# A change to a kernel

A Trainium2 kernel in raw Bass. Each change is traced through the code before it is run; then its result is given, and at the end why.

## The inputs

From the reference program:

~~~python
D_MODEL = 1024
BATCH = 1
SEQ = 256
DEPTH = 2
DEC_BATCH = 8
DEC_SEQ = 4
PAST_LEN = 2048
PAGE_SIZE = 128
RET_HEADS = 4
RET_DK = 64
RET_DV = 128
ML_HEADS = 4
ML_DH = 128
CONV_W = 4
RW_HEADS = 8
RW_DH = 64
RW_LORA_W = 64
RW_LORA_A = 64
RW_LORA_G = 128
RET_W = RET_HEADS * RET_DV
ML_W = ML_HEADS * ML_DH
RW_W = RW_HEADS * RW_DH
BRANCH_W = RET_W
N_BRANCH = 3
RW_COLS = 3 * RW_W + RW_LORA_W + RW_LORA_A + RW_LORA_G
IN_SPLITS = (RET_HEADS * RET_DK, RET_HEADS * RET_DK, RET_W, RET_W,
             ML_W, ML_W, ML_HEADS, ML_HEADS, ML_W,
             RW_COLS, N_BRANCH * D_MODEL)
RW_SPLITS = (RW_W, RW_W, RW_W, RW_LORA_W, RW_LORA_A, RW_LORA_G)
N_IN = sum(IN_SPLITS)
D_FF = 2816
N_EXPERTS = 8
TOP_K = 2
D_FF_EXPERT = 1408
N_DENSE = (DEPTH + 1) // 2
N_MOE = DEPTH // 2
CHUNK = 128
NORM_EPS = 1e-6
GN_EPS = 1e-5
RW_GN_EPS = 64e-5
ROPE_BASE = 10000.0
RW_DECAY_SCALE = 0.606531
kernel_name = 'hybrid_retention_mlstm_rwkv7_moe_step'
~~~

The reference program's inputs, by name, type and shape:

~~~text
x_prompt: float32 [1, 256, 1024]
x_sample: float32 [8, 4, 1024]
state_ret: float32 [2, 8, 4, 64, 128]
state_mlstm_C: float32 [2, 8, 4, 128, 128]
state_mlstm_n: float32 [2, 8, 4, 128]
state_mlstm_m: float32 [2, 8, 4]
state_mlstm_conv: float32 [2, 8, 3, 512]
state_rwkv: float32 [2, 8, 8, 64, 64]
state_rwkv_shift: float32 [2, 8, 1792]
norm_mix: float32 [2, 1024]
w_in: float32 [2, 1024, 7944]
ret_gn: float32 [2, 512]
ml_conv_w: float32 [2, 4, 512]
ml_conv_b: float32 [2, 512]
ml_wq: float32 [2, 4, 128, 128]
ml_wk: float32 [2, 4, 128, 128]
ml_bi: float32 [2, 4]
ml_bf: float32 [2, 4]
ml_gn: float32 [2, 512]
ml_skip: float32 [2, 512]
rw_mu: float32 [2, 1792]
rw_w0: float32 [2, 512]
rw_w2: float32 [2, 64, 512]
rw_a0: float32 [2, 512]
rw_a2: float32 [2, 64, 512]
rw_g2: float32 [2, 128, 512]
rw_kk: float32 [2, 512]
rw_ka: float32 [2, 512]
rw_rk: float32 [2, 512]
rw_gn_w: float32 [2, 512]
rw_gn_b: float32 [2, 512]
w_branch: float32 [2, 3, 512, 1024]
w_out: float32 [2, 1024, 1024]
norm_ffn: float32 [2, 1024]
ffn_w_gate: float32 [1, 1024, 2816]
ffn_w_up: float32 [1, 1024, 2816]
ffn_w_down: float32 [1, 2816, 1024]
moe_router: float32 [1, 1024, 8]
moe_w_gate: float32 [1, 8, 1024, 1408]
moe_w_up: float32 [1, 8, 1024, 1408]
moe_w_down: float32 [1, 8, 1408, 1024]
final_norm: float32 [1024]
~~~

## The kernel

This version passes the check below. Parts that the changes do not touch are left out, as marked.

~~~python
from contextlib import ExitStack
import concourse.bass as bass
import numpy as np
from concourse import mybir
F32 = mybir.dt.float32
ACT = mybir.ActivationFunctionType
ALU = mybir.AluOpType
AX_X = mybir.AxisListType.X
P = 128
DEPTH = 2
D = 1024
KT = D // P
TP, SB, ST = 256, 8, 4
# ... lines 14 to 32 left out
NC = TP // CH + 1
# ... lines 34 to 36 left out
RING = 4
# ... lines 38 to 41 left out
LEVELS = (2, 4, 8, 16, 32)
VEC = {}
_at = 0
for _n, _w in (("norm_mix", 8), ("norm_ffn", 8), ("ret_gn", 4), ("conv_w", 16), ("conv_b", 4), ("ml_gn", 4),
               ("ml_skip", 4), ("mu", 14), ("w0", 4), ("a0", 4), ("kk", 4), ("ka", 4), ("rk", 4), ("gn_w", 4),
               ("gn_b", 4), ("final", 8)):
    VEC[_n] = _at
    _at += _w
NVEC = _at
LW = {}
_at = 0
for _n, _w in (("if", KT * 8), ("wq", 512), ("wk", 512), ("lora", 512), ("g2", 512), ("router", KT * NE)):
    LW[_n] = _at
    _at += _w
# ... lines 56 to 69 stand in the diff
    def put(name, a):
        a = np.asarray(a, np.float32)
        c[:a.shape[0], CON[name]:CON[name] + a.shape[1]] = a
    put("ident", np.eye(P))
    put("ones", np.ones((P, P)))
    half = DK // 2
    other = r // DK * DK + (r % DK + half) % DK
    put("swap", (other[:, None] == r[None, :]))
    put("cent128", np.eye(P) - 1.0 / P)
    same = (r[:, None] // DK == r[None, :] // DK)
    put("cent64", np.eye(P) - same / DK)
    put("ones64", same)
    pos = np.concatenate([np.arange(TP), np.tile(PAST + np.arange(ST), SB)]).astype(np.float32)
    inv = (10000.0 ** (-np.arange(half, dtype=np.float64) / half)).astype(np.float32)
# ... lines 84 to 97 left out
    for name, ok in (("p", np.ones((CH, CH), bool)), ("s", blk)):
# ... lines 99 to 114 left out
    put("bmask", r[:, None] // ST == np.arange(SB)[None, :])
    put("bmask2", (r % CH)[:, None] // ST == np.arange(SB)[None, :])
    put("sel", np.repeat(np.eye(8), P, 1))
    put("eps", np.tile([NORM_EPS, GN_EPS, RW_GN_EPS], (P, 1)))
# ... lines 119 to 130 left out
for _n, _w in (("tri", 128), ("iota", MAXB * MB), ("iotac", MAXB), ("first", PLAN_N), ("more", (MAXB - 1) * NE),
               ("rank", MAXEXTRA * (MAXB - 1) * NE), ("expert", MAXEXTRA * (MAXB - 1) * NE),
               ("block", MAXEXTRA * (MAXB - 1) * NE)):
    PC[_n] = _at
    _at += _w
# ... lines 136 to 163 left out
    def __init__(self, sem, per_layer=1):
        self.sem, self.per = sem, per_layer
# ... lines 166 to 169 left out
        self.sem, self.whole, self.offset = whole.sem, whole, offset
    def __call__(self, layer, k=1):
        return self.whole(layer, self.offset + k)
class Turns:
    def __init__(self):
        self.turn, self.used = 0, [0] * RING
    def take(self):
        s = self.turn % RING
# ... lines 178 to 183 left out
    def loop(self, i, turns, padded=0):
        inner = Turns()
        inner.turn = self.turn
        per = [0] * RING
        for k in range(turns):
            per[(self.turn + k) % RING] += 1
        inner.used = [self.used[s] + i * per[s] for s in range(RING)]
        return inner
    def after(self, passes, turns, padded=0):
        for k in range(turns):
            self.used[(self.turn + k) % RING] += passes
        self.turn += passes * (turns + padded)
GROUPS = ([("mx", j) for j in range(4)] + [("mi", 0), ("mf", 0)] + [("mv", j) for j in range(6)] +
          [("rq", j) for j in range(2)] + [("rk", j) for j in range(2)] + [("rv", j) for j in range(6)] +
          [("mo", j) for j in range(4)] + [("rg", j) for j in range(4)] + [("zrw", j) for j in range(ZT)])
# ... lines 199 to 205 stand in the diff
    first = 0
    for name, n in PLACES:
        if name == place:
            return [u for u in range(NEARLY_DONE) if first < PRODUCTS * u + product <= first + n]
        first += n
    return []
def through(kind):
    return 1 + max(n for n, g in enumerate(GROUPS) if g[0] == kind)
def piece_of(kind, j):
    if kind in ("mi", "mf"):
        return None, 0, False
    if kind in ("mv", "rv"):
        return j // 3, j % 3, j % 3 == 2
# ... lines 219 to 222 left out
def build(nc, a, o):
    with ExitStack() as ctx:
        def sb(name, shape):
            return ctx.enter_context(nc.sbuf_tensor(name, shape, F32))
        def sig(name, per_layer=1):
            return Signal(ctx.enter_context(nc.semaphore(name)), per_layer)
# ... lines 229 to 231 left out
        ring = sb("ring", [P, RING, SLOT])
        lw = sb("lw", [P, NLW])
        vec = sb("vec", [P, DEPTH, NVEC])
        con = sb("con", [P, NCON])
# ... lines 236 to 261 left out
        def C(name, w, rows=P, off=0):
            return con[0:rows, CON[name] + off:CON[name] + off + w]
        def V(l, name, j=0):
            return vec[:, l, VEC[name] + j:VEC[name] + j + 1]
# ... lines 266 to 339 left out
        pick_out = at(13272, T)
        yg = at(13560, D)
        comb, posb = at(14600, NE, T), at(16904, NE, T)
        pcon = at(19208, NPC)
        lg, top, gt, eq, cum, ex, posn = (at(20100 + 24 * k, 3, NE) for k in range(7))
        cnt, cnt2 = at(20270, 3), at(20274, 3)
        crow, prow = at(20300, T), at(20600, T)
        slots_n = (MAXB - 1) * NE
        need, rank = at(20900, slots_n), at(20916, slots_n)
        hits, hits2 = at(20940, MAXEXTRA, slots_n), at(21020, MAXEXTRA, slots_n)
        draft = at(21100, PLAN_N)
        plan = ctx.enter_context(nc.sbuf_tensor("plan", [1, PLAN_N], mybir.dt.int32))
        def PCON(name, w, rows=P, off=0):
# ... lines 353 to 359 stand in the diff
        nm_sq, nm_ms, nm_root, nm_xn = sig("nm_sq", 8), sig("nm_ms"), sig("nm_root"), sig("nm_xn", 8)
        proj, evac = sig("proj", NPROJ), sig("evac", NG)
        pads = sig("pads")
        conv_acc, xc_ok = sig("conv_acc"), sig("xc_ok")
        gate_v, gate_s = sig("gate_rows_vector", 2), sig("gate_rows_scalar", 3)
        u_abs, lf_ok = Part(gate_v, 0), Part(gate_v, 1)
        u_exp, gr_ok, er_ok = Part(gate_s, 0), Part(gate_s, 1), Part(gate_s, 2)
        ml_col, ml_colv = sig("ml_col"), sig("ml_colv")
        mqk_p, mqk_e, kdec_ok = sig("mqk_p", 11), sig("mqk_e", 11), sig("kdec_ok")
        ml_bc, ml_wl, ml_ex, ml_pw = sig("ml_bc", 4), sig("ml_wl", 4), sig("ml_ex", 4), sig("ml_pw", 4)
        ml_s = sig("ml_scores", 4)
        ml_nd, ml_ad, ml_h = sig("ml_nd", 4), sig("ml_ad", 4), sig("ml_h", 4)
        ml_cp, ml_cpe, ml_kb, ml_sc, ml_sca = sig("ml_cp"), sig("ml_cpe"), sig("ml_kb", 8), sig("ml_sc", 8), sig("ml_sca", 8)
# ... lines 373 to 392 left out
        w_cx, w_cxe, w_ct = sig("w_cx"), sig("w_cxe"), sig("w_ct")
# ... lines 394 to 404 left out
        ga_p, ga_a, ga_d = sig("gather_p"), sig("gather_a"), sig("gather_d")
        do_p, yg_a, yg_d = sig("down_p"), sig("yg_a"), sig("yg_d")
        sc_p, sc_e = sig("scatter_p"), sig("scatter_e")
        ETURNS, EPAD = FT + DSL, -(FT + DSL) % RING
        CREDIT_H, CREDIT_Y = 3, 2
        TOK = ((0, P), (P, P), (TP, TS))
        block = ctx.enter_context(nc.Block())
        @block.sync
        def _(sp):
            turns = Turns()
            def load(turns, src, width):
                s, n = turns.take()
                if not isinstance(n, int) or n > 0:
# ... lines 418 to 434 stand in the diff
                        slab = a["mix"][l, bass.ds(j * 4 + (len(EARLY) + k), 1), :, 0:12 * P]
                        load(inner, slab.rearrange("a p n -> p (a n)"), 12 * P)
                turns.after(len(UNITS) // 4, 4)
                for k in range(4):
                    load(turns, a["mix"][l, len(EARLY) + len(UNITS) + k], SLOT)
                if l == 0:
                    with sp.Fori(0, NDENSE) as e:
                        inner = turns.loop(e, FT + KT, 1)
                        for f in range(FT):
                            load(inner, a["gu"][bass.ds(e * FT + f, 1)].rearrange("a p n -> p (a n)"), SLOT)
                        for d in range(KT):
                            load(inner, a["down"][bass.ds(e * KT + d, 1)].rearrange("a p n -> p (a n)"), FT * P)
                    turns.after(NDENSE, FT + KT, 1)
# ... lines 448 to 455 left out
                sp.wait_ge(*rw_y(l))
                sp.dma_start(pcon, a["pcon"]).then_inc(ld_con.sem, 16)
                expert(0, 0)
                sp.wait_ge(*plan_ok(0))
                npass = sp.value_load(plan[0:1, PLAN_N - 1:PLAN_N], min_val=NE, max_val=NE + MAXEXTRA)
                with sp.Fori(1, npass) as i:
                    expert(i, sp.value_load(plan[0:1, bass.ds(i, 1)], min_val=0, max_val=NE - 1))
            sp.wait_ge(*nm_xn(2 * DEPTH, KT))
            sp.dma_start(o["y"], xn[:, :, :]).then_inc(st_y.sem, 16)
            sp.wait_ge(st_y.sem, 16)
        @block.tensor
        def _(pe):
# ... lines 468 to 473 left out
            def norm(n):
                for k in range(KT):
                    pe.wait_ge(*nm_sq(n, k + 1))
                    last = mm(ps[:, 0, 0:T], C("ones", P), norm_sq[:, k, :], start=(k == 0), stop=(k == KT - 1))
                last.then_inc(nm_ms.sem, 1)
            current = [None, None]
            def groups(l, first, end):
                for n in range(first, end):
# ... lines 482 to 485 left out
                    if kind in ("mi", "mf"):
                        if kind == "mi":
                            pe.wait_ge(ld_lw.sem, 16 * (l + 1))
                        off = LW["if"] + (4 if kind == "mf" else 0)
                        for k in range(KT):
                            last = mm(bank[0:NH, 0:T], lw[:, off + 8 * k:off + 8 * k + 4], xn[:, k, :],
# ... lines 492 to 494 left out
                    tokens = kind in ("mv", "rv")
# ... lines 496 to 499 left out
                    for k in range(KT):
                        if tokens:
# ... lines 502 to 506 left out
                                pe.wait_ge(*nm_xn(2 * l, k + 1))
                            w0 = 256 * k + P * part
                            last = mm(bank[:, 0:T], ring[:, s, w0:w0 + P], xn[:, k, :],
                                      start=(k == 0), stop=(k == KT - 1))
                    if is_last:
                        last.then_inc(slot_fr[s].sem, 1)
                    else:
                        last.then_inc(proj.sem, 1)
            def head_norm(q, src, sq, centre, ones):
                for j in range(4):
                    last = mm(ps[:, 4 + j, 0:T], centre, src[:, j, :], start=True, stop=True)
                    last.then_inc(hn_c.sem, 1)
                for j in range(4):
                    pe.wait_ge(hn_s.sem, 4 * q + j + 1)
# ... lines 521 to 526 stand in the diff
                        last = pe.transpose(ps[0:m, 4, 8 * i + 4 * r:8 * i + 4 * r + 4],
                                            (rows[0:NH, 0, c0:c0 + m], rows[0:NH, 3, c0:c0 + m])[r],
                                            C("ident", NH, NH))
                last.then_inc(ml_col.sem, 1)
            def mlstm_qk(l):
                pe.wait_ge(*xc_ok(l))
                for n in range(8):
                    h, which = n // 2, ("wq", "wk")[n % 2]
                    if n >= 2:
                        pe.wait_ge(*mqk_e(l, n - 1))
                    mm(ps[:, 5 + n % 2, 0:T], lw[:, LW[which] + P * h:LW[which] + P * h + P], xc[:, h, :],
                       start=True, stop=True).then_inc(mqk_p.sem, 1)
                for i, (c0, m) in enumerate(TOK):
                    pe.wait_ge(*mqk_e(l, 8 + i - 1))
                    for h in range(NH):
                        last = mm(ps[0:m, 5 + i % 2, P * h:P * h + P], xc[:, h, c0:c0 + m],
                                  lw[:, LW["wk"] + P * h:LW["wk"] + P * h + P], start=True, stop=True)
                    last.then_inc(mqk_p.sem, 1)
            def mlstm_head(l, h):
# ... lines 546 to 553 left out
                pick = con[0:NH, CON["sel"] + P * h:CON["sel"] + P * h + P]
# ... lines 555 to 562 left out
                for bank, part in ((7, "num"), (4, "den")):
                    def left(i):
                        rows_ = TOK[i][1]
                        return mvt[0:rows_, i, P * h:P * h + P] if part == "num" else C("ones", P, rows_)
# ... lines 567 to 576 left out
                    else:
                        mm(ps[:, bank, TP:T], C("ones", P), nq, start=False, stop=True,
                           skip_group_check=True).then_inc(ml_nd.sem, 1)
            def mlstm_state(l):
# ... lines 581 to 586 left out
                for h in range(NH):
                    for i in range(2):
                        last = mm(ps[:, 5, h:h + 1], mkt[:, i, P * h:P * h + P], C("ones", 1),
                                  start=(i == 0), stop=(i == 1))
                last.then_inc(ml_cp.sem, 1)
                for b in range(SB):
# ... lines 593 to 595 left out
                    for h in range(NH):
                        mm(ps[:, 6 + b % 2, P * h:P * h + P], kb[0:TS, b % 2, P * h:P * h + P],
                           mvt[0:TS, 2, P * h:P * h + P], start=True, stop=True)
                        last = mm(ps[:, 5, 8 + NH * b + h:9 + NH * b + h], kb[0:TS, b % 2, P * h:P * h + P],
                                  C("ones", 1, TS), start=True, stop=True)
# ... lines 601 to 603 left out
            def retention_rotate(l):
                pe.wait_ge(*evac(l, through("rk")))
                for j in range(4):
                    mm(ps[:, 4 + j, 0:T], C("swap", P), rqk[:, j, :], start=True, stop=True).then_inc(r_sw.sem, 1)
            def retention_keys(l):
                pe.wait_ge(*r_qr(l))
                for i, (c0, m) in enumerate(TOK):
                    for j in range(2):
                        last = pe.transpose(ps[0:m, 4 + i, P * j:P * j + P], qr[:, 2 + j, c0:c0 + m], C("ident", P))
# ... lines 613 to 664 left out
            def rwkv_prepare(l):
                pe.wait_ge(*w_thl(l))
                pe.wait_ge(*hn_y(l, 2))
                for n in range(12):
# ... lines 669 to 673 left out
                    mm(ps[:, 4 + n % 2, 0:T], lw[r, off:off + P], (lora_g if which == 2 else lora_in)[r, :],
                       start=True, stop=True).then_inc(w_lora.sem, 1)
                    if n >= 2:
                        fill(l, 1)
                pe.wait_ge(*w_lorae(l, 12))
                pe.wait_ge(*w_sq(l))
                for j in range(4):
                    mm(ps[:, 4 + j, 0:T], C("ones64", P), rw_e1[:, j, :], start=True, stop=True)\
                        .then_inc(w_ss.sem, 1)
                fill(l, 24)
                pe.wait_ge(*w_rk(l))
                pe.wait_ge(*w_ssq(l, 4))
                for j in range(4):
                    mm(ps[:, 4 + j, 0:T], C("ones64", P), rw_e2[:, j, :], start=True, stop=True)\
                        .then_inc(w_bo.sem, 1)
                fill(l, 24)
                for c in range(NC):
                    w = CH if c < NC - 1 else TS
                    for j in range(4):
                        last = pe.transpose(ps[0:w, 2 + c % 2, P * j:P * j + P], zs[:, 8 + j, CH * c:CH * c + w],
                                            C("ident", P))
# ... lines 695 to 697 left out
                fill(l, 12)
                pe.wait_ge(*w_vte(l, 5))
            def rwkv_gram(l):
                pe.wait_ge(*w_pre(l))
                for c in range(NC):
                    for p in range(2):
# ... lines 704 to 710 left out
                        if n >= 4:
                            fill(l, 1)
# ... lines 713 to 723 left out
                fill(l, 24)
            def rwkv_invert(l):
# ... lines 726 to 728 left out
                for m in range(len(LEVELS)):
# ... lines 730 to 747 left out
                    if m < len(LEVELS) - 1:
                        for q in range(5):
                            pe.wait_ge(*w_pe(l, 3 * m + q // 2 + 1))
                            for k in range(4):
                                u = 4 * q + k
                                last = pe.transpose(ps[0:CH, 2 + q, P * k:P * k + P], Xc[:, u, :],
                                                    C("ident", P))
                            last.then_inc(w_t.sem, 1)
            def rwkv_tokens(l):
                fill(l, 2)
                pe.wait_ge(*w_pe(l, 15))
                for c in range(NC):
                    for j in range(NP4):
                        last = pe.transpose(ps[:, 2 + c, P * j:P * j + P], BK[:, j, c, :], C("ident", P))
                    last.then_inc(w_bt.sem, 1)
            def head_cols(h):
                return slice(CH * h, CH * h + CH)
            def sample_old_state(l, j0):
                if j0 == 0:
                    pe.wait_ge(ld_rw.sem, 16 * (l + 1))
                for j in (j0, j0 + 1):
                    for b in range(SB):
# ... lines 770 to 777 stand in the diff
                    pe.wait_ge(*w_xt(l, 2))
                    pe.wait_ge(*w_bte(l, 5))
                    pe.wait_ge(*w_sz(l))
                for h in range(2 * NP4):
                    j, p = h // 2, h % 2
                    last = mm(ps[0:CH, 2, head_cols(h)], G[:, c, p, P * j:P * j + CH], UV[:, c, head_cols(h)],
                              start=(h == 0), stop=False, skip_group_check=True)
                if not sample:
                    if c > 0:
                        pe.wait_ge(*w_su(l, c))
                    for j in range(NP4):
                        last = mm(ps[0:CH, 2, P * j:P * j + P], KR[:, j, c, 0:CH], Sbd[:, j, :], start=False,
                                  stop=(j == NP4 - 1), skip_group_check=True)
                last.then_inc(w_r.sem, 1)
# ... lines 792 to 794 left out
                if sample:
                    pe.wait_ge(*w_cxe(l))
                    for j in range(NP4):
                        last = pe.transpose(ps[0:TS, 7, P * j:P * j + P], CX[:, j, 0, :], C("ident", P))
# ... lines 799 to 810 left out
                if c < NC - 2:
                    fill(l, 2)
# ... lines 813 to 822 left out
                    last = mm(ps[CH * p:CH * p + CH, obank, CH * j:CH * j + CH], UV[:, c, head_cols(h)],
                              G[:, c, p, P * j + CH:P * j + P], start=(sample and h < 2), stop=True,
                              skip_group_check=True)
                last.then_inc(w_ob.sem, 1)
                if c < NC - 2:
                    fill(l, 3)
                if c == NC - 2:
                    sample_old_state(l, 2)
            def rwkv_sample_state(l):
                for b in range(SB):
                    pe.wait_ge(*w_kb(l, b + 1))
                    if b >= 2:
                        pe.wait_ge(*w_sta(l, b - 1))
                    for j in range(NP4):
# ... lines 837 to 843 stand in the diff
                              stop=(k == KT - 1))
                if k1 == KT:
                    last.then_inc(u_gate.sem, 1)
            def unit_branch(s, bank, y, k0=0, k1=4):
                for k in range(k0, k1):
                    last = mm(ps[:, bank, 0:T], ring[:, s, P * (KT + k):P * (KT + k) + P], y[:, k, :],
                              start=(k == 0), stop=(k == 3))
                if k1 == 4:
                    last.then_inc(slot_fr[s].sem, 1)
            filled = [0, 0]
            def fill(l, products):
                for _ in range(products):
                    u, k = filled[0] // PRODUCTS, filled[0] % PRODUCTS
                    if k == 0:
                        filled[1] = slab(turns)
                        if u == 0:
                            pe.wait_ge(*evac(l, NG))
                        else:
                            pe.wait_ge(*u_sig(l, u))
                    if k == KT:
                        if u % KT == 0:
                            pe.wait_ge(*hn_y(l, 1 + u // KT))
                        if u > 0:
                            pe.wait_ge(*u_add(l, u))
                    if k < KT:
                        unit_gate(l, filled[1], 0, k, k + 1)
                    else:
                        unit_branch(filled[1], 1, (y_ml, y_ret)[u // KT], k - KT, k - KT + 1)
                    filled[0] = (filled[0] + 1) % (PRODUCTS * NEARLY_DONE)
# ... lines 873 to 896 left out
                        last = mm(ps[:, 6 + d % 2, 0:T], ring[:, s, w0:w0 + P], mixed[:, k, :],
                                  start=(k == 0), stop=(k == KT - 1))
                    last.then_inc((slot_fr[s] if d % 2 else f_out).sem, 1)
            def route():
                for i, (c0, m) in enumerate(TOK):
                    for k in range(KT):
                        pe.wait_ge(*nm_xn(3, k + 1))
                        last = mm(ps[0:m, 6, NE * i:NE * i + NE], xn[:, k, c0:c0 + m],
                                  lw[:, LW["router"] + NE * k:LW["router"] + NE * k + NE],
                                  start=(k == 0), stop=(k == KT - 1))
                last.then_inc(rt_lg.sem, 1)
                for n in range(6):
                    c0, m = TOK[n // 2]
# ... lines 910 to 916 stand in the diff
                        mask = PCON("tri", m, TOK[k][1]) if k == i else C("ones", m, TOK[k][1])
                        mm(ps[0:m, 7, NE * i:NE * i + NE], mask, gt[0:TOK[k][1], k, :], start=(k == 0), stop=(k == i))
                for k, (c0, m) in enumerate(TOK):
                    last = mm(ps[0:1, 7, 32:32 + NE], C("ones", 1, m), gt[0:m, k, :], start=(k == 0), stop=(k == 2))
                last.then_inc(rt_pos.sem, 1)
                pe.wait_ge(*rt_cb(0))
                for bank, src in ((6, ex), (7, posn)):
                    for i, (c0, m) in enumerate(TOK):
                        last = pe.transpose(ps[0:NE, bank, c0:c0 + m], src[0:m, i, :], C("ident", m, m))
                last.then_inc(rt_ct.sem, 1)
            def broadcast_rows():
                pe.wait_ge(*rt_cr(0))
                for n in range(2 * NE):
# ... lines 930 to 932 left out
                    mm(ps[:, 2 * which + e % 2, 0:T], con[0:NE, CON["sel"] + P * e:CON["sel"] + P * e + P],
# ... lines 934 to 992 left out
            def feed_forward():
                with pe.Fori(0, NDENSE) as e:
# ... lines 995 to 1000 left out
                                if f == 0 and w == 0:
                                    pe.wait_ge(*nm_xn(1, k + 1))
                                w0 = P * (KT * w + k)
                                last = mm(ps[:, 2 * (f % 3) + w, 0:T], ring[:, s, w0:w0 + P], xn[:, k, :],
                                          start=(k == 0), stop=(k == KT - 1))
                            last.then_inc((slot_fr[s] if w else g_done).sem, 1)
                    for d in range(KT):
                        s = slab(inner)
                        pe.wait_ge(y_done.sem, e * KT + (d + 1))
                        for f in range(FT):
                            if d == 0:
                                pe.wait_ge(h_done.sem, e * FT + (CREDIT_H + f + 1))
                            last = mm(ps[:, 6 + d % 2, 0:T], ring[:, s, P * f:P * f + P], hid[:, f, :],
# ... lines 1014 to 1020 stand in the diff
                mlstm_columns(l)
                mlstm_qk(l)
                for h in range(NH):
                    mlstm_head(l, h)
                    groups(l, AT_HEADS + 3 * h + 2, AT_HEADS + 3 * h + 3)
                mlstm_state(l)
                pe.wait_ge(*ml_sca(l, 8))
                pe.wait_ge(*ml_cpe(l))
                pe.wait_ge(*ml_out(l))
                head_norm(3 * l, ml_o, ml_sq, C("cent128", P), C("ones", P))
                groups(l, AT_MLNORM, AT_ROTATE)
                pe.wait_ge(*hn_q(l, 4))
                retention_rotate(l)
# ... lines 1034 to 1044 left out
                head_norm(3 * l + 1, ret_o, ret_sq, C("cent128", P), C("ones", P))
                fill(l, 60)
# ... lines 1047 to 1055 left out
                head_norm(3 * l + 2, rw_o, rw_sq, C("cent64", P), C("ones64", P))
# ... lines 1057 to 1065 left out
        def _(act):
# ... lines 1067 to 1073 left out
            def norm(n, npass=None):
                if n % 2 == 1:
                    act.wait_ge(st_rw.sem, 32 * (n // 2 + 1))
                if n == 0:
                    act.wait_ge(ld_x.sem, 16)
# ... lines 1079 to 1087 left out
                A(rstd[:, :], ps[:, 0, 0:T], ACT.Sqrt, scale=1.0 / D, bias=C("eps", 1)).then_inc(nm_root.sem, 1)
            current = [None, 0, 0]
            def projections(l, first, end):
                for n in range(first, end):
# ... lines 1092 to 1094 left out
                        current[0] = (l, kind, piece)
                        current[1:] = turns.take()
                    if is_last:
                        act.wait_ge(slot_fr[current[1]].sem, current[2] + 1)
                    else:
                        act.wait_ge(*proj(l, sum(not piece_of(*g)[2] for g in GROUPS[:n + 1])))
                    src = ps[:, n % 4, 0:T]
                    if kind == "mx":
                        A(mxp[:, j, XPAD:XPAD + TP], src[:, 0:TP], ACT.Copy)
                        dst = mxp[:, j, XPAD + TP:].rearrange("p (b t) -> p b t", b=SB)[:, :, XPAD:]
                        last = A(dst, seq4(src[:, TP:T]), ACT.Copy)
                    elif kind == "zrw":
                        A(z[:, j, 1:1 + TP], src[:, 0:TP], ACT.Copy)
                        dst = z[:, j, 1 + TP:].rearrange("p (b t) -> p b t", b=SB)[:, :, 1:]
                        last = A(dst, seq4(src[:, TP:T]), ACT.Copy)
                    elif kind in ("mi", "mf"):
                        w = 0 if kind == "mi" else 1
                        last = A(rows[0:NH, w, :], src[0:NH, :], ACT.Identity, bias=gate_bias[:, l, w:w + 1])
                    elif kind in ("mv", "rv"):
                        m = TOK[part][1]
                        dst = (mvt if kind == "mv" else rvt)[0:m, part, 256 * piece:256 * piece + 256]
                        last = A(dst, ps[0:m, n % 4, 0:256], ACT.Copy)
                    elif kind in ("rq", "rk"):
                        last = A(rqk[:, j + (2 if kind == "rk" else 0), :], src, ACT.Copy,
                                 scale=1.0 if kind == "rq" else DK ** -0.5)
                    elif kind == "mo":
                        last = A(y_ml[:, j, :], src, ACT.Sigmoid)
                    else:
                        last = A(y_ret[:, j, :], src, ACT.Silu)
                    last.then_inc(evac.sem, 1)
            def head_norm(q, src, sq, n, eps):
                for j in range(4):
                    act.wait_ge(hn_x.sem, 4 * q + j + 1)
                    A(sq[:, j, :], src[:, j, :], ACT.Square).then_inc(hn_s.sem, 1)
                for j in range(4):
                    act.wait_ge(hn_v.sem, 4 * q + j + 1)
                    A(sq[:, j, :], ps[:, 4 + j, 0:T], ACT.Sqrt, scale=1.0 / n, bias=C("eps", 1, P, eps))\
# ... lines 1132 to 1209 left out
            def rwkv_invert(l):
# ... lines 1211 to 1222 left out
                unit_gates(l, "tokens")
# ... lines 1224 to 1231 left out
            def rwkv_chunks(l):
                for c in range(NC):
                    if c == NC - 1:
                        act.wait_ge(*w_cx(l))
# ... lines 1236 to 1239 left out
                    if c < NC - 1:
# ... lines 1241 to 1243 left out
                        unit_gates(l, f"chunk{c}")
                unit_gates(l, "samples")
# ... lines 1246 to 1268 left out
            def experts():
# ... lines 1270 to 1272 left out
                    act.wait_ge(xt_p.sem, n + 1)
                    m = TOK[n // 2][1]
                    A(xt[0:m, n // 2, 0:512], ps[0:m, n, :], ACT.Copy).then_inc(xt_a.sem, 1)
                gathered(0)
                for e in range(NE):
                    act.wait_ge(rt_bc.sem, 2 * e + 1)
                    A(comb[:, e, :], ps[:, e % 2, 0:T], ACT.Copy).then_inc(rt_cbe.sem, 1)
                act.wait_ge(*plan_ok(0))
                npass = act.value_load(plan[0:1, PLAN_N - 1:PLAN_N], min_val=NE, max_val=NE + MAXEXTRA)
                with act.Fori(0, npass) as i:
                    for f in range(FT):
                        act.wait_ge(g_done.sem, i * FT + (FT * NDENSE + f + 1))
                        A(esil[:, f % 3, :], ps[:, 2 * (f % 2), 0:MB], ACT.Silu).then_inc(s_done.sem, 1)
                    gathered(i + 1)
                    act.wait_ge(do_p.sem, i + 1)
                    A(yg[:, 0:512], ps[:, 6, :], ACT.Copy).then_inc(yg_a.sem, 1)
                return npass
            act.wait_ge(ld_con.sem, 64)
            for l in range(DEPTH):
                norm(2 * l)
                projections(l, 0, AT_CONV)
                act.wait_ge(*conv_acc(l))
                A(xc, xc, ACT.Silu).then_inc(xc_ok.sem, 1)
                projections(l, AT_CONV, AT_GATES)
                mlstm_gates(l)
                projections(l, AT_KEYS, AT_HEADS)
                mlstm_qk(l)
                for h in range(NH):
                    mlstm_head(l, h)
                    projections(l, AT_HEADS + 3 * h + 2, AT_HEADS + 3 * h + 3)
                mlstm_state(l)
                projections(l, AT_STATE, AT_MLNORM)
                head_norm(3 * l, ml_o, ml_sq, P, 1)
                projections(l, AT_MLNORM, AT_RET)
                retention(l)
# ... lines 1308 to 1323 left out
        def _(dve):
# ... lines 1325 to 1343 left out
            def head_norm(q, src, sq, finish):
# ... lines 1345 to 1350 left out
                if q % 3 == 1:
                    unit_sums(q // 3, "norm", 0, 1)
                link(last)
                finish()
            def histories(l):
                dve.wait_ge(ld_hist.sem, 32 * (l + 1))
# ... lines 1357 to 1377 left out
                            last = STT(accs, ins, w, accs, MUL, ADD)
                        if k < CONV - 1:
                            link(last)
                last.then_inc(conv_acc.sem, 1)
                if l > 0:
                    dve.wait_ge(st_small.sem, 32 * l)
                dve.tensor_copy(conv_out[:, :, 0:XPAD], mxp[:, :, TP:TP + XPAD])
                src = mxp[:, :, XPAD + TP:].rearrange("p j (b t) -> p j b t", b=SB)[:, :, :, ST:]
                link(dve.tensor_copy(conv_out[:, :, XPAD:].rearrange("p j (b t) -> p j b t", b=SB), src))
                conv_out_ok(l)
            def conv_out_ok(l):
                dve.sem_inc(co_ok.sem, 1)
            def mlstm_gates(l):
                R = [rows[0:NH, k, :] for k in range(4)]
                cum = gate_rows[0:NH, 0, :]
                dve.wait_ge(*evac(l, 6))
                link(TSC(R[2], R[1], -1.0, None, MUL))
                link(TT(R[2], R[2], R[1], MAX))
                TSC(R[1], R[1], 0.0, None, MIN).then_inc(u_abs.sem, 1)
                dve.wait_ge(*u_exp(l))
                link(TT(R[1], R[1], R[2], SUB))
                link(dve.tensor_tensor_scan(R[3], C("reset_mul", T, NH), R[1], 0.0, MUL, ADD))
                link(TT(R[0], R[0], R[3], SUB))
                link(dve.tensor_tensor_scan(cum, C("reset_add", T, NH), R[0], 0.0, ADD, MAX))
                TSC(cum[:, 0:TP], cum[:, 0:TP], 0.0, None, MAX)
                m0b = end(m0[:, l, :], ST)
                link(TT(seq4(cum[:, TP:T]), seq4(cum[:, TP:T]), m0b, MAX))
                TSC(R[1], cum, -1.0, None, MUL)
                TT(R[2], R[3], cum, ADD)
                link(TT(seq4(arow[0:NH, :]), m0b, seq4(cum[:, TP:T]), SUB))
                if l > 0:
                    dve.wait_ge(st_ml.sem, 64 * l)
# ... lines 1410 to 1447 left out
            def mlstm_state(l):
                dve.wait_ge(*ml_cpe(l))
                for b in range(SB):
                    if b >= 2:
                        dve.wait_ge(*ml_sc(l, b - 1))
                    TSC(kb[0:TS, b % 2, :], mkt[0:TS, 2, :], C("bmask", 1, TS, b), None, MUL).then_inc(ml_kb.sem, 1)
# ... lines 1454 to 1472 left out
            def retention(l):
# ... lines 1474 to 1495 left out
                for b in range(SB):
                    if b >= 2:
                        dve.wait_ge(*r_ss(l, b - 1))
                    TSC(rkb[0:TS, b % 2, :], ktd[0:TS, 2, :], C("bmask", 1, TS, b), None, MUL).then_inc(r_kb.sem, 1)
# ... lines 1500 to 1514 left out
            def rwkv_prepare(l):
# ... lines 1516 to 1521 left out
                unit_sums(l, "norm", 1)
                link(TT(zs[:, :, 0:TP], z[:, :, 0:TP], z[:, :, 1:1 + TP], SUB))
                unit_sums(l, "shift", 0, 1)
                TT(zs[:, :, TP:T].rearrange("p j (b t) -> p j b t", b=SB), zq[:, :, :, 0:ST], zq[:, :, :, 1:], SUB)
                for j in range(ZT):
                    last = STT(zs[:, j, 0:TP], zs[:, j, 0:TP], V(l, "mu", j), z[:, j, 1:1 + TP], MUL, ADD)
                    if j == ZT // 2:
                        unit_sums(l, "shift", 1, 2)
# ... lines 1530 to 1539 left out
                unit_sums(l, "shift", 2)
                unit_sums(l, "lora")
# ... lines 1542 to 1549 left out
                unit_sums(l, "square", 0, 1)
# ... lines 1551 to 1553 left out
                unit_sums(l, "square", 1)
# ... lines 1555 to 1560 left out
                unit_sums(l, "bonus", 0, 1)
# ... lines 1562 to 1569 left out
                unit_sums(l, "bonus", 1)
# ... lines 1571 to 1584 left out
                unit_sums(l, "pre")
            def rwkv_gram(l):
# ... lines 1587 to 1594 left out
                unit_sums(l, "gram")
                dve.wait_ge(*w_zab(l, 2))
                for n in range(6):
# ... lines 1598 to 1600 left out
                    for c in range(c0, min(c0 + 2, NC)):
                        src = ps[r, 6 + n % 2, 256 * (c - c0):256 * (c - c0) + 256].rearrange("p (j e) -> p j e", j=4)
                        mask = con[r, CON["a_p" if c < NC - 1 else "a_s"]:][:, 0:CH]
# ... lines 1604 to 1606 left out
                for p in range(2):
                    r = slice(CH * p, CH * p + CH)
                    m0_, m0t = con[0:CH, CON["join0"]:][:, 0:CH], con[r, CON["join0t"]:][:, 0:CH]
# ... lines 1610 to 1614 left out
                    if p == 1:
                        unit_sums(l, "first", 0, 1)
                    eye = con[r, CON["ident64"]:][:, 0:CH]
# ... lines 1618 to 1621 left out
                unit_sums(l, "first", 1)
            def rwkv_invert(l):
# ... lines 1624 to 1637 left out
                unit_sums(l, "tokens")
# ... lines 1639 to 1642 left out
            def rwkv_chunks(l):
                for c in range(NC):
# ... lines 1645 to 1656 left out
                    for p in range(2):
                        r, dg = slice(CH * p, CH * p + CH), slice(CH * p, CH * p + CH)
                        src = ps[r, 4, :].rearrange("p (j e) -> p j e", j=4)[:, :, dg]
                        last = TT(Sbd[r, :, dg], Sbd[r, :, dg], src, ADD)
                    link(last)
                    for p in range(2):
                        r, dg = slice(CH * p, CH * p + CH), slice(CH * p, CH * p + CH)
                        last = TT(Sbd[r, :, dg], Sbd[r, :, dg], end(PL[r, :, c], CH), MUL)
                    last.then_inc(w_su.sem, 1)
                    unit_sums(l, f"chunk{c}")
                for b in range(SB):
                    if b >= 2:
                        dve.wait_ge(*w_st(l, b - 1))
                    TSC(KBm[b % 2], BKt[:, NC - 1, :], C("bmask2", 1, P, b), None, MUL).then_inc(w_kb.sem, 1)
                    if b > 0:
                        rwkv_update(l, b - 1)
                    if b == 2:
                        unit_sums(l, "samples", 0, 1)
                rwkv_update(l, SB - 1)
                unit_sums(l, "samples", 1)
            def rwkv_update(l, b):
                dve.wait_ge(*w_st(l, b + 1))
                src = ps[:, 3 + b % 2, :].rearrange("p (j e) -> p j e", j=4)
                link(TT(S0bd[:, b, :, :], S0bd[:, b, :, :], src, ADD))
                TT(S0bd[:, b, :, :], S0bd[:, b, :, :], end(PL[:, :, 4 + b], P), MUL).then_inc(w_sta.sem, 1)
            def rwkv_finish(l):
                for j in range(4):
                    last = STT(rw_o[:, j, :], rw_o[:, j, :], V(l, "gn_w", j), rw_sq[:, j, :], MUL, MUL)
                link(last)
                for j in range(4):
                    last = STT(rw_o[:, j, :], rw_o[:, j, :], V(l, "gn_b", j), rw_bv[:, j, :], ADD, ADD)
                last.then_inc(hn_y.sem, 1)
                dve.wait_ge(*hn_y(l, 3))
                TT(y_rw[:, :, :], rw_o, rw_g, MUL).then_inc(rw_y.sem, 1)
            def unit_sums(l, place, first=0, end=None):
                for u in units_at(place, PRODUCTS)[first:end]:
                    s, used = turns.take()
                    dve.wait_ge(*u_sig(l, u + 1))
                    dve.wait_ge(slot_fr[s].sem, used + 1)
                    g, m = gate[:, u % 2, :], mixed[:, u % KT, :]
                    TT(m if u < KT else g, ps[:, 1, 0:T], g, MUL).then_inc(u_mul.sem, 1)
                    dve.wait_ge(*u_mul(l, u + 1))
                    if u < KT:
                        dve.sem_inc(u_add.sem, 1)
                    else:
                        TT(m, m, g, ADD).then_inc(u_add.sem, 1)
# ... lines 1703 to 1831 left out
            def feed_forward():
                with dve.Fori(0, NDENSE) as e:
                    inner = turns.loop(e, FT + KT, 1)
                    for f in range(FT):
                        s, used = inner.take()
                        dve.wait_ge(s_done.sem, e * FT + (f + 1))
                        dve.wait_ge(slot_fr[s].sem, used + 1)
                        TT(hid[:, f, :], ps[:, 2 * (f % 3) + 1, 0:T], sil[:, f % 3, :], MUL).then_inc(h_done.sem, 1)
                    for d in range(KT):
                        s, used = inner.take()
                        dve.wait_ge(slot_fr[s].sem, used + 1)
                        TT(X[:, d, :], X[:, d, :], ps[:, 6 + d % 2, 0:T], ADD).then_inc(y_done.sem, 1)
                turns.after(NDENSE, FT + KT, 1)
            for k in range(3):
                dve.sem_inc(h_done.sem, 1)
            for k in range(2):
                dve.sem_inc(y_done.sem, 1)
            dve.wait_ge(ld_con.sem, 64)
            for l in range(DEPTH):
                turns.pass_over(len(EARLY))
                norm(2 * l)
                histories(l)
                conv(l)
                mlstm_gates(l)
                mlstm_keys(l)
                for h in range(NH):
                    mlstm_head(l, h)
                mlstm_state(l)
                head_norm(3 * l, ml_o, ml_sq, lambda: mlstm_finish(l))
                dve.wait_ge(*hn_y(l, 1))
                retention(l)
                head_norm(3 * l + 1, ret_o, ret_sq, lambda: retention_finish(l))
                dve.wait_ge(*hn_y(l, 2))
                rwkv_prepare(l)
# ... lines 1866 to 1878 left out
        def _(pool):
            for l in range(DEPTH):
# ... lines 1881 to 1883 left out
                pool.dma_start(hist[:, :], a["hist"][l]).then_inc(ld_hist.sem, 16)
                pool.dma_start(prev[:, :], a["prev"][l]).then_inc(ld_hist.sem, 16)
# ... lines 1886 to 1923 left out
def kernel(**inputs):
# ... lines 1925 to 1931 left out
    con, dec = shape_constants()
    arrays["con"], arrays["dec"] = con, dec
    vec = [f["norm_mix"], f["norm_ffn"], f["ret_gn"], f["ml_conv_w"].reshape(DEPTH, -1), f["ml_conv_b"], f["ml_gn"],
           f["ml_skip"], f["rw_mu"], f["rw_w0"], f["rw_a0"], f["rw_kk"], f["rw_ka"], f["rw_rk"], f["rw_gn_w"],
           f["rw_gn_b"], _np.stack([f["final_norm"]] * DEPTH)]
    arrays["vec"] = _np.concatenate([tiles(v) for v in vec], 2).transpose(1, 0, 2)
# ... lines 1938 to 1942 left out
    arrays["lw"] = _np.concatenate([
# ... lines 1944 to 2016 left out
~~~

## The check

Each version is built for the chip and then run in the instruction-level simulator with its race detector on. The run must end, and the outputs must be finite and agree with the reference within bounds. A version can fail by a data race, a semaphore race, a deadlock, NaN or inf, wrong values, a read of memory that it has not written, or a refusal by the build. The simulator fills memory that was never written with NaN and refuses most reads of bytes that still belong to an earlier tile.

## Change 1, to the kernel above

~~~diff
--- before.py
+++ after.py
@@ -56,14 +56,15 @@
 NLW = _at
 CON = {}
 _at = 0
-for _n, _w in (("ident", 128), ("ones", 128), ("swap", 128), ("cent128", 128), ("cent64", 128), ("ones64", 128),
+for _n, _w in (("ones", 128), ("eps", 3), ("ident", 128), ("swap", 128), ("cent128", 128), ("cent64", 128), ("ones64", 128),
                ("cos", T), ("sin", T), ("causal_neg", 128), ("sample_neg", TS), ("reset64", T), ("reset_mul", T),
                ("reset_add", T), ("gram_p", 128), ("gram_s", 128), ("a_p", 64), ("a_s", 64), ("ident64", 64),
                ("join0", 64), ("join0t", 64), ("joins", 5 * 64), ("kdec", 12), ("qdec", 2 * TS), ("g4", 2),
-               ("bmask", 8), ("bmask2", 8), ("sel", 1024), ("eps", 3)):
+               ("bmask", 8), ("bmask2", 8), ("sel", 1024)):
     CON[_n] = _at
     _at += _w
 NCON = _at
+CON_HEAD = CON["ident"]
 def shape_constants():
     c = np.zeros((P, NCON), np.float32)
     r = np.arange(P)
@@ -199,7 +200,7 @@
 NG = len(GROUPS)
 AT_CONV, AT_GATES, AT_KEYS, AT_HEADS, AT_STATE, AT_MLNORM, AT_ROTATE, AT_RET, AT_RSTATE = 12, 13, 15, 18, 30, 34, 36, 38, 42
 PLACES = [("norm", 24), ("shift", 36), ("lora", 10), ("square", 24), ("bonus", 24), ("pre", 12), ("gram", 6), ("first", 24),
-          ("tokens", 2)] + [(f"chunk{c}", 5) for c in range(NC - 2)] + [("samples", 15)]
+          ("tokens", 2)] + [(f"chunk{c}", 5) for c in range(NC - 2)] + [(f"chunk{NC - 2}", 4), ("samples", 11)]
 PRODUCTS = KT + 4
 assert sum(n for _, n in PLACES) == PRODUCTS * NEARLY_DONE, sum(n for _, n in PLACES)
 def units_at(place, product):
@@ -353,7 +354,7 @@
             return pcon[0:rows, PC[name] + off:PC[name] + off + w]
         slot_ld = [sig(f"slot_loaded{s}") for s in range(RING)]
         slot_fr = [sig(f"slab_used{s}") for s in range(RING)]
-        ld_con, ld_x, ld_lw, ld_hist = sig("ld_con"), sig("ld_x"), sig("ld_lw"), sig("ld_hist")
+        ld_head, ld_con, ld_x, ld_lw, ld_hist = sig("ld_head"), sig("ld_con"), sig("ld_x"), sig("ld_lw"), sig("ld_hist")
         ld_c0, ld_n0, ld_ret, ld_rw = sig("ld_c0"), sig("ld_n0"), sig("ld_ret"), sig("ld_rw")
         st_ml, st_small, st_ret, st_rw, st_y = sig("st_ml"), sig("st_small"), sig("st_ret"), sig("st_rw"), sig("st_y")
         dch, ach, gch = sig("vector_chain"), sig("scalar_chain"), sig("pool_chain")
@@ -418,17 +419,20 @@
                     sp.wait_ge(slot_fr[s].sem, n)
                 sp.dma_start(ring[:, s, 0:width], src).then_inc(slot_ld[s].sem, 16)
             sp.dma_start(X[:, :, :], a["x"]).then_inc(ld_x.sem, 16)
-            sp.dma_start(con[:, :], a["con"]).then_inc(ld_con.sem, 16)
-            sp.dma_start(vec[:, :, :], a["vec"]).then_inc(ld_con.sem, 16)
+            sp.dma_start(con[:, 0:CON_HEAD], a["con"][:, 0:CON_HEAD]).then_inc(ld_head.sem, 16)
+            sp.dma_start(vec[:, :, :], a["vec"]).then_inc(ld_head.sem, 16)
             sp.dma_start(gate_bias[:, :, :], a["bias"]).then_inc(ld_con.sem, 16)
             sp.dma_start(m0[:, :, :], a["m0"]).then_inc(ld_con.sem, 16)
             for l in range(DEPTH):
                 if l > 0:
                     sp.wait_ge(*x_mix(l - 1, 8))
                     sp.wait_ge(*nm_xn(2 * l - 1, KT))
-                sp.dma_start(lw[:, :], a["lw"][l]).then_inc(ld_lw.sem, 16)
                 for k in range(len(EARLY)):
                     load(turns, a["mix"][l, k], SLOT)
+                    if k == 1:
+                        sp.dma_start(lw[:, :], a["lw"][l]).then_inc(ld_lw.sem, 16)
+                    if l == 0 and k == RING - 1:
+                        sp.dma_start(con[:, CON_HEAD:], a["con"][:, CON_HEAD:]).then_inc(ld_con.sem, 16)
                 with sp.Fori(0, len(UNITS) // 4) as j:
                     inner = turns.loop(j, 4)
                     for k in range(4):
@@ -521,6 +525,7 @@
                     pe.wait_ge(hn_x.sem, 4 * q + j + 1)
                     mm(ps[:, 4 + j, 0:T], ones, sq[:, j, :], start=True, stop=True).then_inc(hn_v.sem, 1)
             def mlstm_columns(l):
+                pe.wait_ge(ld_con.sem, 48)
                 pe.wait_ge(*gr_ok(l))
                 for i, (c0, m) in enumerate(TOK):
                     for r in range(2):
@@ -770,8 +775,9 @@
                         dst = ps[:, 7, :].rearrange("p (j q n) -> p j q n", j=8, q=2)[:, j, :, ST * b:ST * b + ST]
                         src = KR[:, j, NC - 1, :].rearrange("p (q n) -> p q n", q=2)[:, :, ST * b:ST * b + ST]
                         last = mm(dst, S0bd[:, b, j, :], src, start=True, stop=True)
-                if j0 == 2:
-                    last.then_inc(w_cx.sem, 1)
+                    if j == 3:
+                        last.then_inc(w_cx.sem, 1)
+                    fill(l, 1)
             def rwkv_chunk(l, c):
                 sample = c == NC - 1
                 if c == 0:
@@ -837,7 +843,7 @@
                         last = mm(ps[:, 3 + b % 2, P * j:P * j + P], KBm[b % 2][:, P * j:P * j + P],
                                   UV[:, NC - 1, P * j:P * j + P], start=True, stop=True)
                     last.then_inc(w_st.sem, 1)
-                    fill(l, 2 if b < SB - 1 else 1)
+                    fill(l, 2 if b < 3 else 1)
             def unit_gate(l, s, bank, k0, k1):
                 for k in range(k0, k1):
                     last = mm(ps[:, bank, 0:T], ring[:, s, P * k:P * k + P], xn[:, k, :], start=(k == 0),
@@ -910,7 +916,7 @@
                     for k in range(4):
                         last = pe.transpose(ps[0:m, n, P * k:P * k + P], xn[:, 4 * (n % 2) + k, c0:c0 + m], C("ident", P))
                     last.then_inc(xt_p.sem, 1)
-                pe.wait_ge(ld_con.sem, 80)
+                pe.wait_ge(ld_con.sem, 64)
                 pe.wait_ge(*rt_sel(0))
                 for i, (c0, m) in enumerate(TOK):
                     for k in range(i + 1):
@@ -1014,7 +1020,7 @@
                                       start=(f == 0), stop=(f == FT - 1))
                         last.then_inc(slot_fr[s].sem, 1)
                 turns.after(NDENSE, FT + KT, 1)
-            pe.wait_ge(ld_con.sem, 64)
+            pe.wait_ge(ld_head.sem, 32)
             for l in range(DEPTH):
                 norm(2 * l)
                 groups(l, 0, AT_HEADS)
~~~

### Trace

1. The hunks, in order.
- `CON` order: `ones` and `eps` move to the front, and `CON_HEAD = CON["ident"]` is new.
- `PLACES`: `("samples", 15)` becomes `(f"chunk{NC - 2}", 4), ("samples", 11)`.
- A new semaphore `ld_head`.
- SP loads: `con` is split in two. The head and `vec` increment `ld_head`; `gate_bias`, `m0` and the tail of `con` increment `ld_con`. `lw` is issued after `k == 1`, and the tail of `con` after `k == RING - 1` for `l == 0`.
- PE `mlstm_columns`: a new `pe.wait_ge(ld_con.sem, 48)`.
- PE `sample_old_state`: the increment of `w_cx` moves to `j == 3`, and `fill(l, 1)` follows each j.
- PE `rwkv_sample_state`: fill counts fall to 2 for b < 3 and 1 after that.
- PE `route`: the wait on `ld_con` falls from 80 to 64.
- PE body: the opening wait becomes `pe.wait_ge(ld_head.sem, 32)`.

2. Layout of `con`. `ones` takes columns 0 to 127, `eps` 128 to 130, and `ident` starts at 131, so `CON_HEAD` is 131. The two DMAs cover 0:131 and 131:NCON with no gap and no overlap. The set of names and widths is unchanged, so `NCON` is unchanged. `put` and `C` both go through `CON[name]`, so the host array and the reads move together. The layout closes.

3. `PLACES` total. Before, the last part was 15; now it is 4 + 11 = 15, so the assert still holds. The PE side: each call of `sample_old_state` runs j over two values with `fill(l, 1)`, so two calls (`j0` 0 and 2) give 4. In `rwkv_sample_state`, b = 0, 1, 2 give 2 each and b = 3 to 7 give 1 each, which is 6 + 5 = 11. ACT's `rwkv_chunks` calls `unit_gates(l, f"chunk{c}")` for c < NC - 1, and DVE calls `unit_sums(l, f"chunk{c}")`, so the new name for c = NC - 2 is consumed there. The call with `j0 == 0` is in left-out lines. The counts agree.

4. `w_cx`. Formerly it fired after both j of the `j0 == 2` call; now it fires when j is 3, on the last matmul of that j and ahead of the fill. That is still one increment per layer, on the last matmul into bank 7. The fills write bank 0 or 1 (`unit_gate(..., 0, ...)`, `unit_branch(..., 1, ...)`), away from bank 7. The Trainium skill's TensorE page says matmuls complete in program order, so the increment covers the earlier ones. Closed.

5. `ld_head`. Two DMAs, 16 each, give 32, and PE waits for 32, the full sum. PE's first reads of `con` are in `norm`: `C("ones", P)`, inside the head. The first PE use of the tail shown in the printed lines is `C("ident", NH, NH)` in `mlstm_columns`, which is behind `ld_con` 48.

6. `ld_con`. Every printed increment after the change:
- `gate_bias`: 16, running total 16.
- `m0`: 32.
- `con[:, CON_HEAD:]`, once, for `l == 0` and `k == 3`: 48.
- `sp.dma_start(pcon, a["pcon"]).then_inc(ld_con.sem, 16)`: 64.

Before the change the series was con 16, vec 32, bias 48, m0 64, pcon 80. The old waits were 64 at the start of the engines and 80 in `route`. The new PE waits of 48 and 64 match the new series.

7. Are all waits on `ld_con` renumbered? The diff changes three places, all on PE. Two others stand in the kernel and are in no hunk. On ACT, just ahead of its layer loop: `act.wait_ge(ld_con.sem, 64)`. On DVE, after the priming increments of `h_done` and `y_done`: `dve.wait_ge(ld_con.sem, 64)`. Both still ask for 64, while the start-up loads now bring only 48.

8. Can the fourth increment arrive anyway? The `pcon` DMA sits on SP after `sp.wait_ge(*rw_y(l))`. It is followed by `expert(0, 0)` and `plan_ok(0)`, so it belongs to the expert layer l = 1. `rw_y` is incremented only by DVE, in `rwkv_finish`: `TT(y_rw[:, :, :], rw_o, rw_g, MUL).then_inc(rw_y.sem, 1)`. DVE reaches that only inside its layer loop, behind its wait for 64. So `pcon` needs DVE, and DVE needs `pcon`.

9. Follow the start by hand. SP issues X, the con head, vec, bias and m0. Then come slot loads k = 0 and 1, `lw`, k = 2 and 3, and the con tail. The four ring slots are then taken. The next load into slot 0 waits on `slot_fr[0]`, which PE increments only after a group of matmuls. `ld_con` settles at 48.

PE passes 32 on `ld_head`, enters `norm(0)` and stops at `pe.wait_ge(*nm_sq(n, k + 1))`. The squares are made by ACT or DVE inside `norm`, whichever of them the left-out lines give it to. Both stand at 64 with 48 present. No group runs, so `slot_fr[0]` stays at 0 and SP stops too. Pool has no printed increment of `ld_con`, and the old wait of 64 was met by exactly the four SP loads. The pattern holds on every schedule: a closed cycle.

10. Remaining places, briefly. `lw` after `k == 1`: the `mi` group still waits `ld_lw` at 16 * (l + 1), and for l > 0 the reload is still behind `x_mix` and `nm_xn`. SP starts the con tail after k = 3 without a slot wait for l = 0, so the ring alone does not hold it back.

Whether a data race could come earlier: before the stall the only accesses are loads into separate buffers, and no compute engine has read them. Nothing conflicts.

11. Weighing. The layout, fill counts and PE waits are consistent. The finding is the pair of untouched waits for 64 on ACT and DVE, against 48 reachable before layer 1. It is met at the first wait of both engines, is certain, and precedes any compute. The forecast is a hang, with ACT and DVE stuck at `ld_con` and PE and SP stuck behind them.

Verdict before the run: it deadlocks (chance of passing: 3 in 100).

### Result

The version deadlocked.

~~~text
DeadlockException: Deadlock detected!
simulate(): machine quiescent with 37 timeline(s) still parked — deadlock:
  Core 0: ACT waits for SP, SP waits for PE, PE waits for ACT.
  The program has branches, so an instruction said to be still to come may never run.
  Core 0: ACT is stuck at I-5851 (EventSemaphore, just before kernel.py:1092): ld_con (Sem109) is 48 and must be >= 64. SP I-434 (DMACopy, kernel.py:461) would add 16, but comes 125 instructions after I-64, where SP is stuck.
  Core 0: SP is stuck at I-64 (DMACopy, kernel.py:420): slab_used0 (Sem104) is 0 and must be >= 1. PE I-729 (Matmult, 
~~~

## Trying a fix

Step 7 found this fault: `ld_con (Sem109) is 48 and must be >= 64` is ACT's untouched opening wait, and DVE has its twin. Step 8 explains the 16 at SP I-434, step 9 `slab_used0` at 0. The message is cut inside PE I-729. Head waits, then 48 at first tail use, preserve the early start.

~~~diff
--- before.py
+++ after.py
@@ -1116,4 +1116,5 @@
                     elif kind in ("mi", "mf"):
                         w = 0 if kind == "mi" else 1
+                        act.wait_ge(ld_con.sem, 48)
                         last = A(rows[0:NH, w, :], src[0:NH, :], ACT.Identity, bias=gate_bias[:, l, w:w + 1])
                     elif kind in ("mv", "rv"):
@@ -1294,5 +1295,5 @@
                     A(yg[:, 0:512], ps[:, 6, :], ACT.Copy).then_inc(yg_a.sem, 1)
                 return npass
-            act.wait_ge(ld_con.sem, 64)
+            act.wait_ge(ld_head.sem, 32)
             for l in range(DEPTH):
                 norm(2 * l)
@@ -1397,4 +1398,5 @@
                 R = [rows[0:NH, k, :] for k in range(4)]
                 cum = gate_rows[0:NH, 0, :]
+                dve.wait_ge(ld_con.sem, 48)
                 dve.wait_ge(*evac(l, 6))
                 link(TSC(R[2], R[1], -1.0, None, MUL))
@@ -1853,5 +1855,5 @@
             for k in range(2):
                 dve.sem_inc(y_done.sem, 1)
-            dve.wait_ge(ld_con.sem, 64)
+            dve.wait_ge(ld_head.sem, 32)
             for l in range(DEPTH):
                 turns.pass_over(len(EARLY))
~~~

`ld_head` reaches 32 without any engine's help, and `ld_con` reaches 48 before SP needs a freed slot, so the cycle is gone. ACT waits before `gate_bias`, DVE before `reset_mul` and `m0`. The `pcon` increment follows `rw_y`, hence the counted increments. The risk is a read of the tail of `con` in left-out lines of `norm`, `histories`, `conv` or Pool, or a fill-order fault that the hang hid; both look less likely than a pass. Chance of passing: 84 in 100.

The patched version deadlocked.

~~~text
DeadlockException: Deadlock detected!
simulate(): machine quiescent with 5 timeline(s) still parked — deadlock:
  Core 0: ACT waits for PE, PE waits for DVE, DVE waits for ACT.
  The program has branches, so an instruction said to be still to come may never run.
  Core 0: ACT is stuck at I-6263 (EventSemaphore, just before kernel.py:1258): unit_gate (Sem223) is 15 and must be >= 16. PE I-2536 (Matmult, kernel.py:849) would add 1, but comes 5 instructions after I-2531, where PE is stuck; 24 more instructions would add to it.
  Core 0: PE is stuck at I-2531 (EventSemaphore, just before kernel.py:843): w_kb (Sem220) is 3 and must be >= 4. DVE I-7778 (TensorScalarPtr, kernel.py:1678) would add 1, but comes 3 instructions after I-7773, where DVE is stuck; 12 more instructions would add to it.
[cut]
~~~

### A second try, on top of the first

The first cause held: that cycle is gone and one it hid shows. Eleven instead of 15 products at "samples" moves its start from 177 to 181. Unit 14 ends at product 180, so it passes to "chunk3", leaving only unit 15, whose gate ends at 188. The unchanged `unit_sums(l, "samples", 0, 1)` at `b == 2` now picks unit 15. DVE waits for its sigmoid after three `w_kb` increments. PE, with 187 products after b = 2, needs `w_kb` at 4 before completing the gate. ACT needs `unit_gate` at 16, where 15 stands. DVE's own line is cut, but the message says DVE waits for ACT. The `PLACES` line set it off. Unit 15's sum must follow the loop; the last fill completes it.

~~~diff
--- before.py
+++ after.py
@@ -1679,8 +1679,6 @@
                     if b > 0:
                         rwkv_update(l, b - 1)
-                    if b == 2:
-                        unit_sums(l, "samples", 0, 1)
                 rwkv_update(l, SB - 1)
-                unit_sums(l, "samples", 1)
+                unit_sums(l, "samples")
             def rwkv_update(l, b):
                 dve.wait_ge(*w_st(l, b + 1))
~~~

DVE now issues all eight `w_kb` increments without waiting for unit 15. PE's b = 3 fill brings its gate to 188, and the b = 7 fill ends at 192. Its branch needs `u_add` for unit 14, already supplied at `chunk3`. Each unit is still summed once, in order. The run got through the layer's early work, though that alone does not rule out a race, or a later fault in left-out lines; a pass is likely. Chance of passing: 90 in 100.

The patched version passed the check.

The pass confirms that both deadlocks are cured: the opening waits are reachable, and DVE no longer asks for unit 15 in mid-loop. The patched version was not run on a chip. It keeps the split loads and the moved fills. That no left-out line of `norm`, `histories`, `conv` or Pool reads the tail early was a guess in the first forecast; the passing run executed those lines and reported no race, but they are not printed, so the code shown here cannot confirm it. No run tested either 48 wait alone.

## Why change 1 failed

The rule is the code's arithmetic: a wait needs reachable increments. Before the change, four start-up loads brought `ld_con` to 64 with no engine's help. The Trainium skill's page on debugging hangs lists unsatisfiable semaphore waits as a cause, so a chip would hang too.

The second rule concerns places. A consumer that waits partway through a loop may ask only for units that its partner can finish with the tokens given so far. Before the change, `samples` began at product 177 and held units 14 and 15. PE's fills at b = 0 and 1 brought it to 181, past unit 14's end at 180, so the sum at b == 2 could always proceed. The slice `0, 1` picks by position in the list, so once unit 14 moved out it named another unit without any edit to the line.

The trace in hindsight. Steps 7 to 9 decided the first deadlock.

Step 11 is false in "The layout, fill counts and PE waits are consistent" as far as the fills go. The PE totals 4 and 11 are right, but DVE's split of `samples` at b == 2 no longer fits them. Step 3 checked totals and names and never tested `unit_sums(l, "samples", 0, 1)`. The first run stopped too early to reach this; the run of the first try met it.

Step 3 left the `j0 == 0` call to left-out lines. Step 9 left the owner of the squares open; the first message says that PE waits for ACT.

To carry over. When loads move from one semaphore to another, recount every wait on the old semaphore on every engine against the increments reachable before it. When work moves between named places, also recheck any consumer that takes a slice of a place's list partway through a loop.
